# A change to a kernel

A Trainium2 kernel in raw Bass. Each change is traced through the code before it is run; then its result is given, and at the end why.

## The inputs

From the reference program:

~~~python
D_MODEL = 1024
BATCH = 1
SEQ = 256
DEPTH = 1
DEC_BATCH = 1
DEC_SEQ = 32
PAST_LEN = 256
CHUNK = 64
EPS = 1e-6
D_POOL = D_MODEL // 2
POOL_WINDOWS = (2, 4, 8, 16)
POOL_GROUPS = len(POOL_WINDOWS)
POOL_GW = D_POOL // POOL_GROUPS
POOL_OUT_GW = D_MODEL // POOL_GROUPS
POOL_PAD = max(POOL_WINDOWS) - 1
D_CONV = D_MODEL // 2
CONV_WIDTH = 31
CONV_PAD = CONV_WIDTH - 1
N_EXPERTS = 32
TOP_K = 4
D_FF = D_MODEL
SWIGLU_LIMIT = 7.0
SWIGLU_ALPHA = 1.702
D_IN = D_POOL + 2 * D_CONV
kernel_name = "hybrid_pool_conformer_moe_stream_step"
_drawn_inputs = setup_inputs
def setup_inputs(seed: int = 0) -> dict:
    key = jax.random.key(seed)
    ks = jax.random.split(key, 32)
    f32 = jnp.float32
    def nrm(k, shape, scale):
        return jax.random.normal(k, shape, f32) * scale
    D = D_MODEL
    return {
        "x_prompt": nrm(ks[0], (BATCH, SEQ, D), 1.0),
        "x_sample": nrm(ks[1], (DEC_BATCH, DEC_SEQ, D), 1.0),
        "state_pool": nrm(ks[2], (DEPTH, DEC_BATCH, POOL_PAD, D_POOL), 1.0),
        "state_conv": nrm(ks[3], (DEPTH, DEC_BATCH, CONV_PAD, D_CONV), 1.0),
        "c_prompt": nrm(ks[4], (BATCH, D), 1.0),
        "c_sample": nrm(ks[5], (DEC_BATCH, D), 1.0),
        "norm1_g": 1.0 + nrm(ks[6], (DEPTH, D), 0.02),
        "norm2_g": 1.0 + nrm(ks[7], (DEPTH, D), 0.02),
        "final_g": 1.0 + nrm(ks[8], (D,), 0.02),
        "w_ada": nrm(ks[9], (DEPTH, D, 6 * D), 0.3 * D ** -0.5),
        "b_ada": nrm(ks[10], (DEPTH, 6 * D), 0.02),
        "w_in": nrm(ks[11], (DEPTH, D, D_IN), D ** -0.5),
        "pool_w": nrm(ks[12], (DEPTH, POOL_GROUPS, POOL_GW, POOL_OUT_GW), POOL_GW ** -0.5),
        "pool_scale": 1.0 + nrm(ks[13], (DEPTH, D), 0.02),
        "conv_dw": nrm(ks[14], (DEPTH, CONV_WIDTH, D_CONV), CONV_WIDTH ** -0.5),
        "conv_b": nrm(ks[15], (DEPTH, D_CONV), 0.02),
        "conv_ln_g": 1.0 + nrm(ks[16], (DEPTH, D_CONV), 0.02),
        "conv_ln_b": nrm(ks[17], (DEPTH, D_CONV), 0.02),
        "conv_w_out": nrm(ks[18], (DEPTH, D_CONV, D), D_CONV ** -0.5),
        "gate_w": nrm(ks[19], (DEPTH, D, 2 * D), D ** -0.5),
        "gate_b": nrm(ks[20], (DEPTH, 2 * D), 0.02),
        "w_out": nrm(ks[21], (DEPTH, D, D), D ** -0.5),
        "router_w": nrm(ks[22], (DEPTH, D, N_EXPERTS), D ** -0.5),
        "router_b": nrm(ks[23], (DEPTH, N_EXPERTS), 0.01),
        "exp_w_gate": nrm(ks[24], (DEPTH, N_EXPERTS, D, D_FF), D ** -0.5),
        "exp_b_gate": nrm(ks[25], (DEPTH, N_EXPERTS, D_FF), 0.01),
        "exp_w_up": nrm(ks[26], (DEPTH, N_EXPERTS, D, D_FF), D ** -0.5),
        "exp_b_up": nrm(ks[27], (DEPTH, N_EXPERTS, D_FF), 0.01),
        "exp_w_down": nrm(ks[28], (DEPTH, N_EXPERTS, D_FF, D), D_FF ** -0.5),
        "exp_b_down": nrm(ks[29], (DEPTH, N_EXPERTS, D), 0.01),
    }
def setup_inputs(seed=0):
    import zlib
    import numpy as np
    out = dict(_drawn_inputs(seed))
    spreads = {}
    factors = {'state_pool': 3.946,
     'norm2_g': 4.665,
     'final_g': 8.887,
     'pool_scale': 7.116,
     'conv_b': 8.0,
     'conv_ln_g': 8.0,
     'conv_ln_b': 8.0,
     'gate_b': 8.0,
     'router_b': 4.356,
     'exp_b_gate': 31.609,
     'exp_b_up': 32.96,
     'exp_b_down': 64.0}
    for name, (base, spread) in spreads.items():
        noise = np.random.default_rng([zlib.crc32(name.encode()), seed]).standard_normal(out[name].shape)
        drawn = base * np.exp(spread * noise) if base else spread * noise
        out[name] = __import__('jax').numpy.asarray(drawn.astype(out[name].dtype))
    for name, factor in factors.items():
        out[name] = (out[name] * factor).astype(out[name].dtype)
    return out
~~~

## The kernel

This version passes the check below. Parts that the changes do not touch are left out, as marked.

~~~python
from contextlib import ExitStack
import concourse.bass as bass
from concourse import mybir
F32 = mybir.dt.float32
I32 = mybir.dt.int32
ALU = mybir.AluOpType
ACT = mybir.ActivationFunctionType
AX = mybir.AxisListType.X
P = 128
D = 1024
KD = D // P
NP_TOK, NS_TOK = 256, 32
TOK = NP_TOK + NS_TOK
TT = 3
ROWS = [P, P, NS_TOK]
EPS = 1e-6
WINDOWS = (2, 4, 8, 16)
POOL_PAD = max(WINDOWS) - 1
WIDTH = 31
CONV_PAD = WIDTH - 1
DC = D // 2
CT = DC // P
E = 32
TOPK = 4
LIMIT = 7.0
FAR = 3.4028234e38
ALPHA = 1.702
SLOTS = 64
MAX_ITEMS_E = -(-TOK // SLOTS)
MAX_ITEMS = E + TOPK * TOK // SLOTS
N_TAB = MAX_ITEMS + 2
HALF = 512
PSEG = [(POOL_PAD, 0, NP_TOK), (2 * POOL_PAD + NP_TOK, NP_TOK, NS_TOK)]
CSEG = [(CONV_PAD, 0, NP_TOK), (2 * CONV_PAD + NP_TOK, NP_TOK, NS_TOK)]
PEXT = TOK + 2 * POOL_PAD
CEXT = TOK + 2 * CONV_PAD
CW = CEXT - CONV_PAD
RING = 12
SLOT = 2 * D
PIECES = 12
FRONT = ([("ada", 0, k) for k in range(KD)] + [("in", c, 0) for c in (4, 2, 5, 3, 0, 1)]
         + [piece for c in range(8) for piece in (("gate", c, 0), ("ada", 1 + c // 4, 2 * c % 8), ("ada", 1 + c // 4, 2 * c % 8 + 1))]
         + [("pool", 0, 0)] + [("conv", h, 0) for h in range(2)] + [("out", q, h) for h in range(2) for q in range(2)])
N_FRONT = len(FRONT)
F_END = -(-N_FRONT // RING) * RING
USES = [len([f for f in range(N_FRONT) if f % RING == s]) for s in range(RING)]
CONV_SPLIT = 18
STATES_AT, MEAN_AT, VAR_AT = (1, 2), 5, 7
LAST_ORDER = (0, 2, 1)
OUT_ORDER = (0, 2, 1)
WO_BANK = ((4, 5), (7, 4), (6, 6))
H2T_BANK = ((0, 1), (0, 1), (2, 3))
C_N1, C_GB, C_PS, C_CB, C_LG, C_LB, N_COLS = 0, 8, 24, 32, 36, 40, 44
def build(nc, x_prompt, x_sample, state_pool, state_conv, c_prompt, c_sample, norm1_g, norm2_g, final_g,
# ... lines 55 to 57 left out
    with ExitStack() as ctx:
        def sb(name, shape, dt=F32):
            return ctx.enter_context(nc.sbuf_tensor(name, shape, dt))
        def sem(name):
            return ctx.enter_context(nc.semaphore(name))
# ... lines 63 to 65 left out
        ident = sb("ident", [P, P])
        before = sb("before", [P, P])
        ones = sb("ones", [P, P])
        slot_no = sb("slot_no", [P, 2, SLOTS])
        ada_sel = sb("ada_sel", [12, 12, 32])
        bada = sb("bada", [12, HALF])
        n2rows = sb("n2rows", [64, HALF])
        stage = sb("stage", [N_COLS, P])
        c_stage = sb("c_stage", [2 * KD, P])
        c_cols = sb("c_cols", [P, 2 * KD])
        cols = sb("cols", [P, N_COLS])
        dwc = sb("dwc", [P, CT, 32])
        biases = sb("biases", [P, 2, D])
        rw = sb("rw", [P, KD, E])
        rb = sb("rb", [1, E])
        cT = sb("cT", [P, KD, 32])
        csig = sb("csig", [P, 16])
        shc = sb("shc", [P, 2 * KD])
        scc = sb("scc", [P, 2 * KD])
# ... lines 85 to 99 left out
        def view(start, *shape):
            n = 1
            for s in shape:
                n *= s
            a = arena[:, start:start + n]
            if len(shape) == 2:
                a = a.rearrange("p (a b) -> p a b", b=shape[1])
            return a
        hT = view(0, KD, TOK)
# ... lines 109 to 114 left out
        rows = view(12276, 3, HALF)
# ... lines 116 to 145 left out
        bank = [ctx.enter_context(nc.psum_tensor(f"bank{i}", [P, HALF], F32)) for i in range(8)]
        slot_ld = [sem(f"slot_ld{s}") for s in range(RING)]
        piece_used = sem("piece_used")
        x_ld = sem("x_ld")
        c_ld = sem("c_ld")
        cols_ld = sem("cols_ld")
        cT1 = sem("cT1")
        c_cols_ready = sem("c_cols_ready")
        dw_ld = sem("dw_ld")
        st_ld = sem("st_ld")
        ada_ld = sem("ada_ld")
        n2_ld = sem("n2_ld")
        router_ld = sem("router_ld")
# ... lines 159 to 169 left out
        cols_ready = sem("cols_ready")
        csig_ready = sem("csig_ready")
        cT_ready = sem("cT_ready")
        dwT = sem("dwT")
        dw_ready = sem("dw_ready")
        stT = sem("stT")
        hist_ready = sem("hist_ready")
        xT = sem("xT")
        xT_ev = sem("xT_ev")
        ada_mm = sem("ada_mm")
        rows_ready = sem("rows_ready")
        modT = sem("modT")
        mod_ready = sem("mod_ready")
        hT_ready = sem("hT_ready")
        in_mm = sem("in_mm")
        in_ev = sem("in_ev")
        sig_ready = sem("sig_ready")
        u_ready = sem("u_ready")
# ... lines 188 to 199 left out
        zeroed = sem("zeroed")
# ... lines 201 to 264 left out
        stored = sem("stored")
        mod_rows = nc.dram_tensor("mod_rows", (2, 2, 2 * D), F32, kind="Internal").ap()
        wada_v = w_ada[0].rearrange("(k p) n -> k p n", p=P)
        win_v = w_in[0].rearrange("(k p) n -> p k n", p=P)
        gate_v = gate_w[0].rearrange("(k p) n -> p k n", p=P)
        poolw_v = pool_w[0].rearrange("g c o -> c g o")
        convw_v = conv_w_out[0].rearrange("(k p) n -> p k n", p=P)
# ... lines 272 to 275 left out
        def front_piece(f):
            kind, a, b = FRONT[f]
            slot = ring[:, f % RING, :]
            if kind == "ada":
                return wada_v[b][:, 4 * HALF * a:4 * HALF * (a + 1)], slot
            if kind in ("in", "gate"):
                src = win_v if kind == "in" else gate_v
                return src[:, :, 256 * a:256 * (a + 1)], slot.rearrange("p (k n) -> p k n", k=KD)
            if kind == "pool":
                return poolw_v, slot[:, 0:D].rearrange("p (k n) -> p k n", k=CT)
            if kind == "conv":
                return convw_v[:, :, HALF * a:HALF * (a + 1)], slot.rearrange("p (k n) -> p k n", k=CT)
            return (wout_v[:, 4 * a:4 * a + 4, HALF * b:HALF * (b + 1)], slot.rearrange("p (k n) -> p k n", k=4))
        def front_ready(eng, f):
            eng.wait_ge(slot_ld[f % RING], 16 * (f // RING + 1))
        first_of = {}
        for f, (kind, a, b) in enumerate(FRONT):
            first_of.setdefault((kind, a), f)
        ada_piece = {(a, b): f for f, (kind, a, b) in enumerate(FRONT) if kind == "ada"}
        pool_stage = [biases[0:POOL_PAD, 0, 0:DC], biases[0:CONV_PAD, 0, DC:D]]
        dw_stage = biases[0:WIDTH, 1, 0:DC]
        out_stage = [biases[0:POOL_PAD, 1, DC:D], biases[0:POOL_PAD, 1, 0:DC],
                     biases[0:CONV_PAD, 0, DC:D], biases[0:CONV_PAD, 0, 0:DC]]
        def last_bank(t, hh):
            return bank[5][32 * hh:32 * hh + 32, :] if t == 2 else bank[(6, 3)[t] + hh][:, :]
        def turned(eng, i, t, half):
            eng.wait_ge(h2T_mm, 2 * i + 1 + half)
            r = ROWS[t]
            src = bank[H2T_BANK[t][half]][:, 0:4 * r].rearrange("p (k n) -> p k n", n=r)
            dst = h2T_s[:, 4 * half:4 * half + 4, :] if t == 2 else h2T[:, 4 * half:4 * half + 4, P * t:P * (t + 1)]
            if half == 0:
                nc.scalar.activation(dst, src, ACT.Copy).then_inc(h2T_ev[0], 1)
            else:
                nc.vector.tensor_copy(dst, src).then_inc(h2T_ev[1], 1)
        block = ctx.enter_context(nc.Block())
        @block.sync
        def _(sp):
            sp.dma_start(x[:, 0:2, :], x_prompt[0].rearrange("(t p) d -> p t d", p=P)).then_inc(x_ld, 16)
            sp.dma_start(x[0:NS_TOK, 2, :], x_sample[0]).then_inc(x_ld, 16)
            for f in range(N_FRONT):
                if f >= RING:
                    sp.wait_ge(piece_used, f - RING + 1)
                src, dst = front_piece(f)
                sp.dma_start(dst, src).then_inc(slot_ld[f % RING], 16)
            def expert(e, last_use):
                for i in range(PIECES):
                    sp.wait_ge(piece_used, last_use(i))
                    w = (wg_v, wu_v, wd_v)[i // 4]
                    sp.dma_start(ring[:, i, :].rearrange("p (k n) -> p k n", k=2),
                                 w[e][:, 2 * (i % 4):2 * (i % 4) + 2, :]).then_inc(slot_ld[i], 16)
            expert(0, lambda i: max(f for f in range(N_FRONT) if f % RING == i) + 1)
            sp.wait_ge(base_ready, 1)
            with sp.Fori(1, E) as e:
                at = sp.value_load(base_i[0:1, bass.ds(e, 1)], min_val=1, max_val=MAX_ITEMS)
                expert(e, lambda i: at * PIECES + (F_END - PIECES + i + 1))
            sp.dma_start(fgb, final_g.rearrange("(a d) -> a d", a=1).broadcast_to([P, D])).then_inc(fg_ld, 16)
            for i, t in enumerate(LAST_ORDER):
                sp.wait_ge(y_ready, i + 1)
                dst = y_sample[0] if t == 2 else y_prompt[0, P * t:P * (t + 1), :]
                sp.dma_start(dst, ybuf[0:ROWS[t], t, :]).then_inc(stored, 16)
            sp.wait_ge(stored, 16 * (4 + TT))
        @block.gpsimd
        def _(pool):
            g = nc.gpsimd
            n = [0]
            def step(ins):
                n[0] += 1
                ins.then_inc(chain_p, 1)
                pool.wait_ge(chain_p, n[0])
# ... lines 345 to 363 left out
            for w in range(CT):
                pool.wait_ge(pu_ready, w + 1)
                if w == 0:
                    pool.wait_ge(hist_ready, 1)
                    pool.wait_ge(mod_ready, 2)
                src = up_ext[:, w, :]
                for d in range(w + 1):
                    lo = (1 << (d + 1)) - 1
# ... lines 372 to 396 left out
            with pool.Fori(1, items) as n_i:
                e = pool.value_load(owner_i[0:1, bass.ds(n_i, 1)], min_val=0, max_val=E - 1)
                for i in range(PIECES):
                    pool.wait_ge(slot_ld[i], (e + (USES[i] + 1)) * 16)
                    pool.sem_inc(weights_ready, 1)
        @block.scalar
        def _(act):
            a = nc.scalar
            for at, src in ((0, c_prompt[0]), (KD, c_sample[0])):
                act.dma_start(c_stage[at:at + KD, :], src.rearrange("(k p) -> k p", p=P)).then_inc(c_ld, 16)
            small = [(C_N1, norm1_g[0], 8), (C_GB, gate_b[0], 16), (C_PS, pool_scale[0], 8), (C_CB, conv_b[0], 4),
                     (C_LG, conv_ln_g[0], 4), (C_LB, conv_ln_b[0], 4)]
            for at, src, k in small:
                act.dma_start(stage[at:at + k, :], src.rearrange("(k p) -> k p", p=P)).then_inc(cols_ld, 16)
            act.dma_start(bada[:, :], b_ada[0].rearrange("(k n) -> k n", n=HALF)).then_inc(ada_ld, 16)
            act.dma_start(dw_stage, conv_dw[0]).then_inc(dw_ld, 16)
            act.dma_start(pool_stage[0], state_pool[0, 0]).then_inc(st_ld, 16)
            act.dma_start(pool_stage[1], state_conv[0, 0]).then_inc(st_ld, 16)
            act.wait_ge(c_cols_ready, 1)
            a.activation(csig[:, :], c_cols[:, :], ACT.Sigmoid).then_inc(csig_ready, 1)
            n2 = norm2_g[0].rearrange("(a j n) -> a j n", a=1, n=HALF)
            act.wait_ge(zeroed, 1)
            for j in range(2):
                for gg in range(2):
                    act.dma_start(n2rows[32 * j + gg:32 * j + gg + 1, :], n2[:, j, :]).then_inc(n2_ld, 16)
            act.dma_start(rw[:, :, :], router_w[0].rearrange("(k p) e -> p k e", p=P)).then_inc(router_ld, 16)
            act.dma_start(rb[:, :], router_b[0:1, :]).then_inc(router_ld, 16)
            act.wait_ge(x_ld, 32)
            for t in range(TT):
                r = ROWS[t]
                a.activation(view(2304 + D * t, D)[0:r, :], x[0:r, t, :], ACT.Square,
                             accum_out=stat[0:r, t:t + 1]).then_inc(ssq, 1)
            act.wait_ge(mean2, 1)
            a.activation(stat[:, 4:7], stat[:, 8:11], ACT.Sqrt).then_inc(sqrt_ready, 1)
            act.wait_ge(ada_mm, 1)
            a.activation(rows[:, 0, :], bank[4][:, :], ACT.Copy).then_inc(rows_ready, 1)
            act.wait_ge(stT, 1)
            act.wait_ge(xn_ready, 3)
            act.wait_ge(xT, KD)
            a.activation(up_ext[:, :, NP_TOK + POOL_PAD:NP_TOK + 2 * POOL_PAD],
                         bank[6][:, 0:CT * 32].rearrange("p (c n) -> p c n", n=32)[:, :, 0:POOL_PAD],
                         ACT.Copy).then_inc(hist_ready, 1)
            a.activation(uc_ext[:, :, NP_TOK + CONV_PAD:NP_TOK + 2 * CONV_PAD],
                         bank[6][:, 128:128 + CT * 32].rearrange("p (c n) -> p c n", n=32)[:, :, 0:CONV_PAD],
                         ACT.Copy).then_inc(hist_ready, 1)
            for n in range(12):
                if n in (0, 1, 4, 5):
# ... lines 444 to 453 left out
            for n in range(2 * KD):
# ... lines 455 to 462 left out
                elif n == STATES_AT[1] + 1:
                    for i, dst in enumerate((new_pool_p, new_pool_s, new_conv_p, new_conv_s)):
                        act.wait_ge(out_ev, i + 1)
                        act.dma_start(dst[0, 0], out_stage[i]).then_inc(stored, 16)
                elif n == MEAN_AT:
                    act.wait_ge(mean_mm, 1)
                    act.wait_ge(u_ready, CT)
                    a.activation(ln_mean, bank[6][:, 0:CW], ACT.Copy, scale=1.0 / DC).then_inc(mean_ready, 1)
                    act.wait_ge(cen_ready, 1)
                    a.activation(tmp[:, :, :], yc[:, :, :], ACT.Square).then_inc(sq_ready, 1)
                elif n == 9:
                    act.wait_ge(ada_mm, 2)
                    a.activation(rows[:, 1, :], bank[4][:, :], ACT.Copy).then_inc(rows_ready, 1)
                    act.wait_ge(rows_ready, 2)
                    for j in range(4):
                        act.dma_start(mod_rows[0][:, HALF * j:HALF * (j + 1)], rows[32 * j:32 * j + 2, 1, :]) \
                            .then_inc(rows_out[0], 16)
# ... lines 480 to 482 left out
                elif n == VAR_AT + 1:
                    act.wait_ge(yn_ready, 1)
                    for c in range(CT):
                        a.activation(tmp[:, c, :], yc[:, c, :], ACT.Sigmoid, scale=cols[:, C_LG + c:C_LG + c + 1],
                                     bias=cols[:, C_LB + c:C_LB + c + 1]).then_inc(zsig_ready, 1)
            act.wait_ge(ada_mm, 3)
            a.activation(rows[:, 2, :], bank[5][:, :], ACT.Copy).then_inc(rows_ready, 1)
            def spread(buf, b, at, done):
                for gg, r in ((0, P), (1, NS_TOK)):
                    act.dma_start(buf[0:r, gg, :], mod_rows[b][gg:gg + 1, D * at:D * (at + 1)].broadcast_to([r, D])) \
                        .then_inc(done, 16)
            act.wait_ge(rows_out[0], 64)
            spread(g1b, 0, 0, spread_ld[0])
# ... lines 496 to 554 left out
        def _(dve):
            v = nc.vector
            n = [0]
            def step(ins):
                n[0] += 1
                ins.then_inc(chain_v, 1)
                dve.wait_ge(chain_v, n[0])
            def rstd(sums, count):
                ins = v.tensor_scalar(stat[:, 8:11], sums, 1.0 / D, EPS, ALU.mult, ALU.add)
                ins.then_inc(mean2, 1)
                dve.wait_ge(sqrt_ready, count)
                step(v.reciprocal(stat[:, 4:7], stat[:, 4:7]))
# ... lines 567 to 580 left out
            for k in range(KD):
                dve.wait_ge(xT, k + 1)
                v.tensor_copy(hT[:, k, :], bank[k % 4][:, 0:TOK]).then_inc(xT_ev, 1)
            dve.wait_ge(colT, 1)
            v.tensor_copy(cols[:, :], bank[5][:, 0:N_COLS]).then_inc(cols_ready, 1)
            dve.wait_ge(cols_ready, 1)
            v.memset(uc_ext[:, :, 0:CONV_PAD], 0.0).then_inc(hist0_ready, 1)
            dve.wait_ge(const, 7)
            v.reciprocal(invc[:, :, :], invc[:, :, :]).then_inc(mod_ready, 1)
            dve.wait_ge(modT, 1)
            modv = bank[7][:, :].rearrange("p (r j m) -> p j r m", r=4, m=32)
            four = "p (j r g) -> p j r g"
            step(v.tensor_copy(shc[:, :].rearrange(four, j=2, g=2), modv[:, 0:2, :, 0:2]))
            step(v.tensor_copy(scc[:, :].rearrange(four, j=2, g=2), modv[:, 2:4, :, 0:2]))
            for gg in range(2):
                s = scc[:, :].rearrange("p (k g) -> p g k", g=2)[:, gg, :]
                ins = v.scalar_tensor_tensor(out=s, in0=s, scalar=1.0, in1=cols[:, C_N1:C_N1 + KD],
                                             op0=ALU.add, op1=ALU.mult)
                step(ins) if gg == 0 else ins.then_inc(mod_ready, 1)
            dve.wait_ge(mod_ready, 2)
            dve.wait_ge(xT_ev, KD)
            for k in range(KD):
                for gg, (t0, m) in enumerate(((0, NP_TOK), (NP_TOK, NS_TOK))):
                    ins = v.tensor_scalar(hT[:, k, t0:t0 + m], hT[:, k, t0:t0 + m], scc[:, 2 * k + gg:2 * k + gg + 1],
                                          shc[:, 2 * k + gg:2 * k + gg + 1], ALU.mult, ALU.add)
                ins.then_inc(hT_ready, 1)
            dve.wait_ge(dwT, 1)
            dve.wait_ge(const, 7)
            v.tensor_copy(dwc[:, :, 0:WIDTH], bank[5][:, 0:CT * 32].rearrange("p (c n) -> p c n", n=32)[:, :, 0:WIDTH]) \
# ... lines 610 to 613 left out
            def glu(tiles):
                for c in tiles:
                    m_in = c + 2 if c < 2 else c + 4
                    dve.wait_ge(in_mm, m_in + 1)
                    dve.wait_ge(sig_ready, c + 1)
                    for c0, t0, m in CSEG:
                        ins = v.tensor_tensor(uc_ext[:, c, c0:c0 + m], bank[m_in % 4][:, t0:t0 + m],
                                              sig_g[:, c, t0:t0 + m], ALU.mult)
                    ins.then_inc(u_ready, 1)
# ... lines 623 to 667 left out
            dve.wait_ge(act_c_ready, 1)
            dve.wait_ge(out_ev, 4)
            v.memset(h2[:, 2, :], 0.0).then_inc(h2_zero, 1)
            dve.wait_ge(rows_ready, 3)
            dve.wait_ge(n2_ld, 64)
            v.scalar_tensor_tensor(out=rows[0:64, 2, :], in0=rows[0:64, 2, :], scalar=1.0, in1=n2rows[:, :],
                                   op0=ALU.add, op1=ALU.mult).then_inc(a2rows, 1)
            dve.wait_ge(gate_ev, 2 * KD)
            for m in range(KD):
# ... lines 677 to 688 left out
            def add_output(t, hh, src, done):
                r, gg, cs = ROWS[t], t // 2, slice(HALF * hh, HALF * (hh + 1))
                part = view(13812 + HALF * hh, HALF)[0:r, :]
                v.tensor_tensor(part, src, g1b[0:r, gg, cs], ALU.mult).then_inc(wo_ev, 1)
                wo_reads[0] += 1
                dve.wait_ge(wo_ev, wo_reads[0])
                v.tensor_tensor(x[0:r, t, cs], x[0:r, t, cs], part, ALU.add).then_inc(done, 1)
# ... lines 696 to 726 left out
            def wide(ap):
                return ap.broadcast_to([P, TT, E])
# ... lines 729 to 763 left out
            def one_hot():
                for t in range(TT):
                    ins = v.tensor_scalar(oh[:, t, :], slot_no[:, 0, :], item_col[:, 0, t:t + 1], None, ALU.is_equal)
                ins.then_inc(oh_ready, 1)
# ... lines 768 to 796 left out
            def add_back(tiles, count):
                dve.wait_ge(scat_mm, count)
                for t in tiles:
                    r = ROWS[t]
                    for hh in range(2):
                        cs = slice(HALF * hh, HALF * (hh + 1))
                        src = bank[5][32 * hh:32 * hh + 32, :] if t == 2 else bank[6 + hh][:, :]
                        ins = v.tensor_tensor(acc[0:r, t, cs], acc[0:r, t, cs], src, ALU.add)
                ins.then_inc(scat_add, 1)
# ... lines 806 to 846 left out
            def last_results(i, t):
                r = ROWS[t]
                dve.wait_ge(last_mm, i + 1)
                for hh in range(2):
                    cs = slice(HALF * hh, HALF * (hh + 1))
                    v.tensor_tensor(acc[0:r, t, cs], last_bank(t, hh), g2b[0:r, t // 2, cs], ALU.mult).then_inc(last_mul, 1)
                for hh in range(2):
                    cs = slice(HALF * hh, HALF * (hh + 1))
                    dve.wait_ge(last_mul, 2 * i + hh + 1)
                    v.tensor_tensor(x[0:r, t, cs], x[0:r, t, cs], acc[0:r, t, cs], ALU.add).then_inc(x3_ready, 1)
            def finish(i, t):
                r = ROWS[t]
                dve.wait_ge(ssq3, 2 * i + 2)
                step(v.tensor_tensor(stat[:, t:t + 1], stat[:, 18 + t:19 + t], stat[:, 21 + t:22 + t], ALU.add))
                v.tensor_scalar(stat[:, 8 + t:9 + t], stat[:, t:t + 1], 1.0 / D, EPS, ALU.mult, ALU.add).then_inc(mean2, 1)
                dve.wait_ge(sqrt_ready, 2 + TT + i)
                step(v.reciprocal(stat[:, 4 + t:5 + t], stat[:, 4 + t:5 + t]))
                if i == 0:
                    dve.wait_ge(fg_ld, 16)
                v.scalar_tensor_tensor(out=ybuf[0:r, t, :], in0=x[0:r, t, :], scalar=stat[0:r, 4 + t:5 + t],
                                       in1=fgb[0:r, :], op0=ALU.mult, op1=ALU.mult).then_inc(y_ready, 1)
# ... lines 868 to 873 left out
        def _(pe):
            mm, tr = nc.tensor.matmul, nc.tensor.transpose
            def keep_warm(count, out, src):
                for _ in range(count):
                    mm(out, ident[:, :], src, start=True, stop=True)
# ... lines 879 to 881 left out
            def modulation(b, out, ks, used_before=0):
                for k in ks:
                    f = ada_piece[(b, k)]
                    front_ready(pe, f)
                    for j in range(4):
                        ins = mm(out[32 * j:32 * j + 32, :], cT[:, k, :], ring[:, f % RING, HALF * j:HALF * (j + 1)],
                                 start=(k == 0), stop=(k == KD - 1), skip_group_check=True)
                        if k == ks[0] and j == 0 and used_before:
                            ins.then_inc(piece_used, used_before)
                    ins.then_inc(ada_mm if k == KD - 1 else piece_used, 1)
                    if k == KD - 3:
                        for j in range(4):
                            mm(out[32 * j:32 * j + 32, :], ada_sel[:, 4 * b + j, :], bada[:, :], start=False, stop=False,
                               skip_group_check=True)
            pe.wait_ge(cT_ready, 1)
            modulation(0, bank[4], range(0, 4))
            pe.wait_ge(xn_ready, TT)
            for k in range(KD):
                if k >= 4:
                    pe.wait_ge(xT_ev, k - 3)
                for t in range(TT):
                    r = ROWS[t]
                    ins = tr(bank[k % 4][:, P * t:P * t + r], h2[0:r, t, P * k:P * (k + 1)], ident[0:r, 0:r])
                ins.then_inc(xT, 1)
            modulation(0, bank[4], range(4, 5))
            pe.wait_ge(ada_ld, 16)
            modulation(0, bank[4], range(5, 6))
            pe.wait_ge(c_cols_ready, 1)
            pe.wait_ge(cols_ld, 16 * 6)
            tr(bank[5][:, 0:N_COLS], stage[:, :], ident[0:N_COLS, 0:N_COLS]).then_inc(colT, 1)
            modulation(0, bank[4], range(6, KD))
            pe.wait_ge(rows_ready, 1)
            for r in range(4):
                ins = tr(bank[7][:, P * r:P * (r + 1)], rows[:, 0, P * r:P * (r + 1)], ident[:, :])
            ins.then_inc(modT, 1)
            pe.wait_ge(xT_ev, KD)
            keep_warm(3, bank[3][:, :], rows[:, 0, :])
            pe.wait_ge(xT_ev, KD)
            for n in range(12):
                f = first_of[("in", (4, 2, 5, 3, 0, 1)[n // 2])]
                w = front_piece(f)[1]
                front_ready(pe, f)
                if n >= 4:
                    m = n - 4
                    if m in (0, 1, 4, 5):
                        pe.wait_ge(sig_ready, (m if m < 2 else m - 2) + 1)
                    elif m < 8:
                        pe.wait_ge(u_ready, (m - 2 if m < 4 else m - 4) + 1)
                for k in range(KD):
                    if n == 0:
                        pe.wait_ge(hT_ready, k + 1)
                    ins = mm(bank[n % 4][:, 0:TOK], w[:, k, P * (n % 2):P * (n % 2 + 1)], hT[:, k, :],
                             start=(k == 0), stop=(k == KD - 1))
                    if k == 0 and n % 2 == 0:
                        ins.then_inc(piece_used, 1)
                ins.then_inc(in_mm, 1)
                if n == 1:
                    pe.wait_ge(cols_ready, 1)
                    pe.wait_ge(dw_ld, 16)
                    for c in range(CT):
                        ins = tr(bank[5][:, 32 * c:32 * c + WIDTH], dw_stage[:, P * c:P * (c + 1)], ident[0:WIDTH, 0:WIDTH])
                    ins.then_inc(dwT, 1)
                    pe.wait_ge(st_ld, 32)
                    for c in range(CT):
                        tr(bank[6][:, 32 * c:32 * c + POOL_PAD], pool_stage[0][:, P * c:P * (c + 1)], ident[0:POOL_PAD, 0:POOL_PAD])
                    for c in range(CT):
                        ins = tr(bank[6][:, 128 + 32 * c:128 + 32 * c + CONV_PAD], pool_stage[1][:, P * c:P * (c + 1)],
                                 ident[0:CONV_PAD, 0:CONV_PAD])
                    ins.then_inc(stT, 1)
            for n in range(2 * KD):
                f = first_of[("gate", n // 2)]
                w = front_piece(f)[1]
# ... lines 954 to 958 left out
                for k in range(KD):
                    ins = mm(bank[n % 4][:, 0:TOK], w[:, k, P * (n % 2):P * (n % 2 + 1)], hT[:, k, :],
                             start=(k == 0), stop=(k == KD - 1))
                    if k == 0 and n in (0, 8):
                        ins.then_inc(piece_used, 1)
                ins.then_inc(gate_mm, 1)
                if n % 2:
# ... lines 966 to 968 left out
                    modulation(b, bank[3 + b], range(n % 8 - 1, n % 8 + 1), used_before=1)
                if n in STATES_AT:
                    pe.wait_ge(hist_ready, 2)
                    pe.wait_ge(mod_ready, 2)
                    pe.wait_ge(u_ready, 4)
                    pe.wait_ge(pu_ready, 4)
                    src, width, r = ((up_ext, PEXT, POOL_PAD), (uc_ext, CEXT, CONV_PAD))[n - STATES_AT[0]]
# ... lines 976 to 1020 left out
            def piece(hh, k):
                f = first_of[("out", 0)] + 2 * hh + k // 4
                front_ready(pe, f)
                return front_piece(f)[1][:, k % 4, :]
            def out_half(t, hh, used_before):
                for k in range(KD):
                    w = piece(hh, k)
                    if t == 0 and hh == 0:
                        pe.wait_ge(merged_ready, k + 1)
                    ins = mm(bank[WO_BANK[t][hh]][:, :], merged[:, k, P * t:P * (t + 1)], w, start=(k == 0), stop=(k == KD - 1))
                    if k == 0 and used_before:
                        ins.then_inc(piece_used, used_before)
                ins.then_inc(wo_mm, 1)
            def turn(i, t):
                r = ROWS[t]
                pe.wait_ge(h2_ready, i + 1)
                for half in range(2):
                    if t == 1:
                        pe.wait_ge(h2T_ev[half], 1)
                    for k in range(4 * half, 4 * half + 4):
                        ins = tr(bank[H2T_BANK[t][half]][:, r * (k % 4):r * (k % 4 + 1)], h2[0:r, t, P * k:P * (k + 1)],
                                 ident[0:r, 0:r])
                        if t == 1 and k == 0:
                            ins.then_inc(piece_used, 2 + F_END - N_FRONT - 1)
                    ins.then_inc(h2T_mm, 1)
            pe.wait_ge(rows_ready, 3)
            out_half(0, 0, 1)
            out_half(0, 1, 0)
            for k in range(0, KD, 2):
# ... lines 1050 to 1062 left out
            def logits(i, t):
                r = ROWS[t]
                out = bank[6][0:r, E * t:E * (t + 1)]
                for half in range(2):
                    pe.wait_ge(h2T_ev[half], i + 1)
                for k in range(KD):
                    lhs = h2T[:, k, P * t:P * t + r] if t < 2 else h2T_s[:, k, :]
                    mm(out, lhs, rw[:, k, :], start=(k == 0), stop=False)
                return mm(out, ones[0:1, 0:r], rb[:, :], start=False, stop=True)
# ... lines 1072 to 1095 left out
            def gather(n_next, before_used=None):
                pe.wait_ge(oh_ready, n_next + 1)
                if not isinstance(n_next, int):
                    pe.wait_ge(xg_ev, n_next)
                for t in range(TT):
                    for hh in range(2):
                        ins = mm(bank[0][64 * hh:64 * hh + 64, :], oh[:, t, :],
                                 h2[:, t, HALF * hh:HALF * (hh + 1)], start=(t == 0), stop=(t == TT - 1),
                                 skip_group_check=True)
                        if t == 0 and hh == 0 and before_used:
                            ins.then_inc(before_used, 1)
                ins.then_inc(xg_mm, 1)
            def turn_tokens(n_next):
                pe.wait_ge(xg_ev, n_next + 1)
                for j in range(4):
                    ins = tr(bank[1][:, P * j:P * (j + 1)], xg[:, P * j:P * (j + 1)], ident[:, :])
                ins.then_inc(xgT_mm, 1)
# ... lines 1113 to 1127 left out
            def bias(out, row, before_used=None):
                for hh in range(2):
                    ins = mm(out[64 * hh:64 * hh + 64, :], mine[:, :],
                             bias_table[:, row, HALF * hh:HALF * (hh + 1)], start=True, stop=False, skip_group_check=True)
                    if hh == 0 and before_used:
                        ins.then_inc(before_used, 1)
            def half_of(buf, k):
                return buf[:, P * (k % 4) + 64 * (k // 4):P * (k % 4) + 64 * (k // 4) + 64]
            def scatter(tiles, group, before_used=None):
                if not isinstance(group, int):
                    pe.wait_ge(scat_add, group + 1)
                for t in tiles:
                    for hh in range(2):
                        out = bank[5][32 * hh:32 * hh + 32, :] if t == 2 else bank[6 + hh][:, :]
                        ins = mm(out, ohwT[64 * hh:64 * hh + 64, P * t:P * t + ROWS[t]],
                                 ysb[64 * hh:64 * hh + 64, :], start=True, stop=True, skip_group_check=True)
                        if hh == 0 and t == tiles[0] and before_used:
                            ins.then_inc(before_used, 1)
                ins.then_inc(scat_mm, 1)
# ... lines 1147 to 1176 left out
                def turn_ohw():
                    pe.wait_ge(ohw_ready, n + 1)
                    pe.wait_ge(xgT_ev, n + 2)
                    for t in range(TT):
                        ins = tr(bank[1][:, P * t:P * (t + 1)], ohw[:, t, :], ident[:, :])
                    ins.then_inc(ohwT_mm, 1)
# ... lines 1183 to 1192 left out
_INS = ["x_prompt", "x_sample", "state_pool", "state_conv", "c_prompt", "c_sample", "norm1_g", "norm2_g", "final_g",
# ... lines 1194 to 1196 left out
_OUTS = [(1, 256, 1024), (1, 32, 1024), (1, 1, 15, 512), (1, 1, 30, 512), (1, 1, 15, 512), (1, 1, 30, 512)]
def kernel(**inputs):
# ... lines 1199 to 1204 left out
    for name in _INS:
        a = _np.ascontiguousarray(inputs[name])
        arrays[f"in_{name}"] = a
        args.append(nc.dram_tensor(f"in_{name}", a.shape, _mybir.dt.from_np(a.dtype), kind="ExternalInput").ap())
    for i, shape in enumerate(_OUTS):
        args.append(nc.dram_tensor(f"out_{i}", shape, _mybir.dt.float32, kind="ExternalOutput").ap())
# ... lines 1211 to 1214 left out
~~~

## The check

Each version is built for the chip and then run in the instruction-level simulator with its race detector on. The run must end, and the outputs must be finite and agree with the reference within bounds. A version can fail by a data race, a semaphore race, a deadlock, NaN or inf, wrong values, a read of memory that it has not written, or a refusal by the build. The simulator fills memory that was never written with NaN and refuses most reads of bytes that still belong to an earlier tile.

## Change 1, to the kernel above

~~~diff
--- before.py
+++ after.py
@@ -38,7 +38,8 @@
 RING = 12
 SLOT = 2 * D
 PIECES = 12
-FRONT = ([("ada", 0, k) for k in range(KD)] + [("in", c, 0) for c in (4, 2, 5, 3, 0, 1)]
+FRONT = ([("mod1", 0, i) for i in range(2)] + [("in", c, 0) for c in (4, 2)]
+         + [("mod1", g, i) for g in range(1, 4) for i in range(2)] + [("in", c, 0) for c in (5, 3, 0, 1)]
          + [piece for c in range(8) for piece in (("gate", c, 0), ("ada", 1 + c // 4, 2 * c % 8), ("ada", 1 + c // 4, 2 * c % 8 + 1))]
          + [("pool", 0, 0)] + [("conv", h, 0) for h in range(2)] + [("out", q, h) for h in range(2) for q in range(2)])
 N_FRONT = len(FRONT)
@@ -265,6 +266,7 @@
         stored = sem("stored")
         mod_rows = nc.dram_tensor("mod_rows", (2, 2, 2 * D), F32, kind="Internal").ap()
         wada_v = w_ada[0].rearrange("(k p) n -> k p n", p=P)
+        wada_cols = w_ada[0].rearrange("(k p) n -> p k n", p=P)
         win_v = w_in[0].rearrange("(k p) n -> p k n", p=P)
         gate_v = gate_w[0].rearrange("(k p) n -> p k n", p=P)
         poolw_v = pool_w[0].rearrange("g c o -> c g o")
@@ -276,6 +278,8 @@
         def front_piece(f):
             kind, a, b = FRONT[f]
             slot = ring[:, f % RING, :]
+            if kind == "mod1":
+                return wada_cols[:, :, 256 * (4 * b + a):256 * (4 * b + a + 1)], slot.rearrange("p (k n) -> p k n", k=KD)
             if kind == "ada":
                 return wada_v[b][:, 4 * HALF * a:4 * HALF * (a + 1)], slot
             if kind in ("in", "gate"):
@@ -310,6 +314,16 @@
         block = ctx.enter_context(nc.Block())
         @block.sync
         def _(sp):
+            small = [(stage[at:at + k, :], src.rearrange("(k p) -> k p", p=P), cols_ld) for at, src, k in
+                     ((C_N1, norm1_g[0], 8), (C_GB, gate_b[0], 16), (C_PS, pool_scale[0], 8), (C_CB, conv_b[0], 4),
+                      (C_LG, conv_ln_g[0], 4), (C_LB, conv_ln_b[0], 4))]
+            small += [(dw_stage, conv_dw[0], dw_ld), (pool_stage[0], state_pool[0, 0], st_ld),
+                      (pool_stage[1], state_conv[0, 0], st_ld)]
+            n2 = norm2_g[0].rearrange("(a j n) -> a j n", a=1, n=HALF)
+            small += [(n2rows[32 * j + gg:32 * j + gg + 1, :], n2[:, j, :], n2_ld) for j in range(2) for gg in range(2)]
+            small += [(rw[:, :, :], router_w[0].rearrange("(k p) e -> p k e", p=P), router_ld),
+                      (rb[:, :], router_b[0:1, :], router_ld)]
+            sp.wait_ge(zeroed, 1)
             sp.dma_start(x[:, 0:2, :], x_prompt[0].rearrange("(t p) d -> p t d", p=P)).then_inc(x_ld, 16)
             sp.dma_start(x[0:NS_TOK, 2, :], x_sample[0]).then_inc(x_ld, 16)
             for f in range(N_FRONT):
@@ -317,6 +331,8 @@
                     sp.wait_ge(piece_used, f - RING + 1)
                 src, dst = front_piece(f)
                 sp.dma_start(dst, src).then_inc(slot_ld[f % RING], 16)
+                for dst, src, done in small[3 * (f - 1):3 * f] if f else []:
+                    sp.dma_start(dst, src).then_inc(done, 16)
             def expert(e, last_use):
                 for i in range(PIECES):
                     sp.wait_ge(piece_used, last_use(i))
@@ -365,7 +381,7 @@
                 pool.wait_ge(pu_ready, w + 1)
                 if w == 0:
                     pool.wait_ge(hist_ready, 1)
-                    pool.wait_ge(mod_ready, 2)
+                    pool.wait_ge(mod_ready, 1)
                 src = up_ext[:, w, :]
                 for d in range(w + 1):
                     lo = (1 << (d + 1)) - 1
@@ -404,23 +420,10 @@
             a = nc.scalar
             for at, src in ((0, c_prompt[0]), (KD, c_sample[0])):
                 act.dma_start(c_stage[at:at + KD, :], src.rearrange("(k p) -> k p", p=P)).then_inc(c_ld, 16)
-            small = [(C_N1, norm1_g[0], 8), (C_GB, gate_b[0], 16), (C_PS, pool_scale[0], 8), (C_CB, conv_b[0], 4),
-                     (C_LG, conv_ln_g[0], 4), (C_LB, conv_ln_b[0], 4)]
-            for at, src, k in small:
-                act.dma_start(stage[at:at + k, :], src.rearrange("(k p) -> k p", p=P)).then_inc(cols_ld, 16)
             act.dma_start(bada[:, :], b_ada[0].rearrange("(k n) -> k n", n=HALF)).then_inc(ada_ld, 16)
-            act.dma_start(dw_stage, conv_dw[0]).then_inc(dw_ld, 16)
-            act.dma_start(pool_stage[0], state_pool[0, 0]).then_inc(st_ld, 16)
-            act.dma_start(pool_stage[1], state_conv[0, 0]).then_inc(st_ld, 16)
             act.wait_ge(c_cols_ready, 1)
             a.activation(csig[:, :], c_cols[:, :], ACT.Sigmoid).then_inc(csig_ready, 1)
-            n2 = norm2_g[0].rearrange("(a j n) -> a j n", a=1, n=HALF)
             act.wait_ge(zeroed, 1)
-            for j in range(2):
-                for gg in range(2):
-                    act.dma_start(n2rows[32 * j + gg:32 * j + gg + 1, :], n2[:, j, :]).then_inc(n2_ld, 16)
-            act.dma_start(rw[:, :, :], router_w[0].rearrange("(k p) e -> p k e", p=P)).then_inc(router_ld, 16)
-            act.dma_start(rb[:, :], router_b[0:1, :]).then_inc(router_ld, 16)
             act.wait_ge(x_ld, 32)
             for t in range(TT):
                 r = ROWS[t]
@@ -428,8 +431,12 @@
                              accum_out=stat[0:r, t:t + 1]).then_inc(ssq, 1)
             act.wait_ge(mean2, 1)
             a.activation(stat[:, 4:7], stat[:, 8:11], ACT.Sqrt).then_inc(sqrt_ready, 1)
-            act.wait_ge(ada_mm, 1)
-            a.activation(rows[:, 0, :], bank[4][:, :], ACT.Copy).then_inc(rows_ready, 1)
+            for g in range(4):
+                act.wait_ge(ada_mm, g + 1)
+                if g >= 2:
+                    act.wait_ge(modT, g - 1)
+                cs = slice(256 * (g % 2), 256 * (g % 2) + 256)
+                a.activation(rows[0:64, 0, cs], bank[4][0:64, cs], ACT.Copy).then_inc(rows_ready, 1)
             act.wait_ge(stT, 1)
             act.wait_ge(xn_ready, 3)
             act.wait_ge(xT, KD)
@@ -471,9 +478,9 @@
                     act.wait_ge(cen_ready, 1)
                     a.activation(tmp[:, :, :], yc[:, :, :], ACT.Square).then_inc(sq_ready, 1)
                 elif n == 9:
-                    act.wait_ge(ada_mm, 2)
+                    act.wait_ge(ada_mm, 5)
                     a.activation(rows[:, 1, :], bank[4][:, :], ACT.Copy).then_inc(rows_ready, 1)
-                    act.wait_ge(rows_ready, 2)
+                    act.wait_ge(rows_ready, 5)
                     for j in range(4):
                         act.dma_start(mod_rows[0][:, HALF * j:HALF * (j + 1)], rows[32 * j:32 * j + 2, 1, :]) \
                             .then_inc(rows_out[0], 16)
@@ -485,7 +492,7 @@
                     for c in range(CT):
                         a.activation(tmp[:, c, :], yc[:, c, :], ACT.Sigmoid, scale=cols[:, C_LG + c:C_LG + c + 1],
                                      bias=cols[:, C_LB + c:C_LB + c + 1]).then_inc(zsig_ready, 1)
-            act.wait_ge(ada_mm, 3)
+            act.wait_ge(ada_mm, 6)
             a.activation(rows[:, 2, :], bank[5][:, :], ACT.Copy).then_inc(rows_ready, 1)
             def spread(buf, b, at, done):
                 for gg, r in ((0, P), (1, NS_TOK)):
@@ -587,23 +594,22 @@
             v.memset(uc_ext[:, :, 0:CONV_PAD], 0.0).then_inc(hist0_ready, 1)
             dve.wait_ge(const, 7)
             v.reciprocal(invc[:, :, :], invc[:, :, :]).then_inc(mod_ready, 1)
-            dve.wait_ge(modT, 1)
-            modv = bank[7][:, :].rearrange("p (r j m) -> p j r m", r=4, m=32)
-            four = "p (j r g) -> p j r g"
-            step(v.tensor_copy(shc[:, :].rearrange(four, j=2, g=2), modv[:, 0:2, :, 0:2]))
-            step(v.tensor_copy(scc[:, :].rearrange(four, j=2, g=2), modv[:, 2:4, :, 0:2]))
-            for gg in range(2):
-                s = scc[:, :].rearrange("p (k g) -> p g k", g=2)[:, gg, :]
-                ins = v.scalar_tensor_tensor(out=s, in0=s, scalar=1.0, in1=cols[:, C_N1:C_N1 + KD],
-                                             op0=ALU.add, op1=ALU.mult)
-                step(ins) if gg == 0 else ins.then_inc(mod_ready, 1)
-            dve.wait_ge(mod_ready, 2)
             dve.wait_ge(xT_ev, KD)
-            for k in range(KD):
-                for gg, (t0, m) in enumerate(((0, NP_TOK), (NP_TOK, NS_TOK))):
-                    ins = v.tensor_scalar(hT[:, k, t0:t0 + m], hT[:, k, t0:t0 + m], scc[:, 2 * k + gg:2 * k + gg + 1],
-                                          shc[:, 2 * k + gg:2 * k + gg + 1], ALU.mult, ALU.add)
-                ins.then_inc(hT_ready, 1)
+            for g in range(4):
+                dve.wait_ge(modT, g + 1)
+                modv = bank[7][:, 128 * (g % 2):128 * (g % 2) + 128].rearrange("p (k m) -> p k m", k=2)
+                step(v.tensor_copy(shc[:, 4 * g:4 * g + 4].rearrange("p (k g) -> p k g", k=2), modv[:, :, 0:2]))
+                for gg in range(2):
+                    ins = v.scalar_tensor_tensor(out=scc[:, 4 * g:4 * g + 4].rearrange("p (k g) -> p g k", k=2)[:, gg, :],
+                                                 in0=modv[:, :, 32 + gg], scalar=1.0, in1=cols[:, C_N1 + 2 * g:C_N1 + 2 * g + 2],
+                                                 op0=ALU.add, op1=ALU.mult)
+                    step(ins) if gg == 0 else ins.then_inc(mod_ready, 1)
+                dve.wait_ge(mod_ready, 2 + g)
+                for k in range(2 * g, 2 * g + 2):
+                    for gg, (t0, m) in enumerate(((0, NP_TOK), (NP_TOK, NS_TOK))):
+                        ins = v.tensor_scalar(hT[:, k, t0:t0 + m], hT[:, k, t0:t0 + m], scc[:, 2 * k + gg:2 * k + gg + 1],
+                                              shc[:, 2 * k + gg:2 * k + gg + 1], ALU.mult, ALU.add)
+                    ins.then_inc(hT_ready, 1)
             dve.wait_ge(dwT, 1)
             dve.wait_ge(const, 7)
             v.tensor_copy(dwc[:, :, 0:WIDTH], bank[5][:, 0:CT * 32].rearrange("p (c n) -> p c n", n=32)[:, :, 0:WIDTH]) \
@@ -668,7 +674,7 @@
             dve.wait_ge(act_c_ready, 1)
             dve.wait_ge(out_ev, 4)
             v.memset(h2[:, 2, :], 0.0).then_inc(h2_zero, 1)
-            dve.wait_ge(rows_ready, 3)
+            dve.wait_ge(rows_ready, 6)
             dve.wait_ge(n2_ld, 64)
             v.scalar_tensor_tensor(out=rows[0:64, 2, :], in0=rows[0:64, 2, :], scalar=1.0, in1=n2rows[:, :],
                                    op0=ALU.add, op1=ALU.mult).then_inc(a2rows, 1)
@@ -894,7 +900,34 @@
                             mm(out[32 * j:32 * j + 32, :], ada_sel[:, 4 * b + j, :], bada[:, :], start=False, stop=False,
                                skip_group_check=True)
             pe.wait_ge(cT_ready, 1)
-            modulation(0, bank[4], range(0, 4))
+            pe.wait_ge(ada_ld, 16)
+            def modulation1(g):
+                cs = slice(256 * (g % 2), 256 * (g % 2) + 256)
+                if g:
+                    pe.wait_ge(rows_ready, g)
+                for k in range(KD + 1):
+                    for i in range(2):
+                        f = FRONT.index(("mod1", g, i))
+                        if k == 0:
+                            front_ready(pe, f)
+                        out = bank[4][32 * i:32 * i + 32, cs]
+                        if k < KD:
+                            ins = mm(out, cT[:, k, :], front_piece(f)[1][:, k, :], start=(k == 0), stop=False,
+                                     skip_group_check=True)
+                        else:
+                            ins = mm(out, ada_sel[:, 2 * i + g // 2, :], bada[:, cs], start=False, stop=True,
+                                     skip_group_check=True)
+                ins.then_inc(ada_mm, 1)
+            def turn_modulation1(g):
+                pe.wait_ge(rows_ready, g + 1)
+                if g:
+                    pe.wait_ge(mod_ready, g + 1)
+                for c in range(2):
+                    at = 256 * (g % 2) + P * c
+                    ins = tr(bank[7][:, 128 * (g % 2) + 64 * c:128 * (g % 2) + 64 * c + 64], rows[0:64, 0, at:at + P],
+                             ident[0:64, 0:64])
+                ins.then_inc(modT, 1)
+            modulation1(0)
             pe.wait_ge(xn_ready, TT)
             for k in range(KD):
                 if k >= 4:
@@ -902,40 +935,43 @@
                 for t in range(TT):
                     r = ROWS[t]
                     ins = tr(bank[k % 4][:, P * t:P * t + r], h2[0:r, t, P * k:P * (k + 1)], ident[0:r, 0:r])
+                    if k == 0 and t == 0:
+                        ins.then_inc(piece_used, 2)
                 ins.then_inc(xT, 1)
-            modulation(0, bank[4], range(4, 5))
-            pe.wait_ge(ada_ld, 16)
-            modulation(0, bank[4], range(5, 6))
+            turn_modulation1(0)
             pe.wait_ge(c_cols_ready, 1)
             pe.wait_ge(cols_ld, 16 * 6)
             tr(bank[5][:, 0:N_COLS], stage[:, :], ident[0:N_COLS, 0:N_COLS]).then_inc(colT, 1)
-            modulation(0, bank[4], range(6, KD))
-            pe.wait_ge(rows_ready, 1)
-            for r in range(4):
-                ins = tr(bank[7][:, P * r:P * (r + 1)], rows[:, 0, P * r:P * (r + 1)], ident[:, :])
-            ins.then_inc(modT, 1)
             pe.wait_ge(xT_ev, KD)
-            keep_warm(3, bank[3][:, :], rows[:, 0, :])
-            pe.wait_ge(xT_ev, KD)
-            for n in range(12):
+            for g in range(4):
+                for n in range(4):
+                    f = first_of[("in", (4, 2)[n // 2])]
+                    front_ready(pe, f)
+                    for k in range(2 * g, 2 * g + 2):
+                        pe.wait_ge(hT_ready, k + 1)
+                        ins = mm(bank[n][:, 0:TOK], front_piece(f)[1][:, k, P * (n % 2):P * (n % 2 + 1)], hT[:, k, :],
+                                 start=(k == 0), stop=(k == KD - 1))
+                    if g == 3:
+                        ins.then_inc(in_mm, 1)
+                if g < 3:
+                    modulation1(g + 1)
+                    turn_modulation1(g + 1)
+            for n in range(4, 12):
                 f = first_of[("in", (4, 2, 5, 3, 0, 1)[n // 2])]
                 w = front_piece(f)[1]
                 front_ready(pe, f)
-                if n >= 4:
-                    m = n - 4
-                    if m in (0, 1, 4, 5):
-                        pe.wait_ge(sig_ready, (m if m < 2 else m - 2) + 1)
-                    elif m < 8:
-                        pe.wait_ge(u_ready, (m - 2 if m < 4 else m - 4) + 1)
+                m = n - 4
+                if m in (0, 1, 4, 5):
+                    pe.wait_ge(sig_ready, (m if m < 2 else m - 2) + 1)
+                else:
+                    pe.wait_ge(u_ready, (m - 2 if m < 4 else m - 4) + 1)
                 for k in range(KD):
-                    if n == 0:
-                        pe.wait_ge(hT_ready, k + 1)
                     ins = mm(bank[n % 4][:, 0:TOK], w[:, k, P * (n % 2):P * (n % 2 + 1)], hT[:, k, :],
                              start=(k == 0), stop=(k == KD - 1))
                     if k == 0 and n % 2 == 0:
-                        ins.then_inc(piece_used, 1)
+                        ins.then_inc(piece_used, 8 if n == 4 else 1)
                 ins.then_inc(in_mm, 1)
-                if n == 1:
+                if n == 4:
                     pe.wait_ge(cols_ready, 1)
                     pe.wait_ge(dw_ld, 16)
                     for c in range(CT):
@@ -969,7 +1005,7 @@
                     modulation(b, bank[3 + b], range(n % 8 - 1, n % 8 + 1), used_before=1)
                 if n in STATES_AT:
                     pe.wait_ge(hist_ready, 2)
-                    pe.wait_ge(mod_ready, 2)
+                    pe.wait_ge(mod_ready, 5)
                     pe.wait_ge(u_ready, 4)
                     pe.wait_ge(pu_ready, 4)
                     src, width, r = ((up_ext, PEXT, POOL_PAD), (uc_ext, CEXT, CONV_PAD))[n - STATES_AT[0]]
@@ -1043,7 +1079,7 @@
                         if t == 1 and k == 0:
                             ins.then_inc(piece_used, 2 + F_END - N_FRONT - 1)
                     ins.then_inc(h2T_mm, 1)
-            pe.wait_ge(rows_ready, 3)
+            pe.wait_ge(rows_ready, 6)
             out_half(0, 0, 1)
             out_half(0, 1, 0)
             for k in range(0, KD, 2):
~~~

### Trace

1. Hunks in diff order.
 - FRONT: eight ("ada", 0, k) pieces become eight ("mod1", g, i) pieces mixed with the "in" pieces; ring slots, `slot_ld`, `piece_used`.
 - `wada_cols` view and a "mod1" branch in `front_piece`.
 - sync: waits `zeroed`, then takes over the small loads (`cols_ld`, `dw_ld`, `st_ld`, `n2_ld`, `router_ld`), three after each piece from f=1.
 - gpsimd: `mod_ready` wait 2 becomes 1.
 - scalar: small loads removed; one `rows` copy becomes four of 64 x 256; `ada_mm`, `rows_ready` and `modT` counts shift.
 - vector: modulation in four groups (`shc`, `scc`, `hT`, bank 7, `mod_ready` up to 5); `rows_ready` 3 becomes 6.
 - tensor: `modulation1`, `turn_modulation1`, `piece_used` bumps of 2 and 8, removed `keep_warm`, first four "in" outputs done in K groups; the dw/state transposes move from `if n == 1` to `if n == 4`; `mod_ready` 2 becomes 5, `rows_ready` 3 becomes 6.

2. Do the FRONT counts still match? Old: 8+6+24+1+2+4 = 45. New: 2+2+6+4 = 14, then 24+7, again 45. N_FRONT, F_END = 48 and USES are unchanged. f0,1 are mod1 group 0; f2,3 are in 4 and 2; f4..9 are mod1 groups 1 to 3; f10..13 are in 5, 3, 0, 1.
 `piece_used`: +2 at the first transpose (f0,1), +8 at n=4 (10 in all, f0..f9), +1 at n=6, 8, 10 (13), +1 at gate n=0 (14). The old count at gate n=0 was 7+6+1 = 14. Each bump sits on a matmul issued after the last reader of its pieces, and the Trainium skill states that matmuls complete in program order. Sync needs `piece_used` >= 1 for f=12, >= 2 for f=13 and >= 3 for f=14, all reachable without a cycle through the ring.

3. Layout of the modulation. Piece (g, i) takes columns 256*(4i+g) of w_ada: i=0 is shift, i=1 is scale. Its bias row is (4i+g)//2 = 2i + g//2 at offset 256*(g%2), which is `ada_sel[:, 2 * i + g // 2, :]` with `bada[:, cs]`. The slot view is 8 x 256 = 2048 = SLOT. Outputs go to bank 4, partitions 0:32 and 32:64. The transposed block of 64 columns has shift at 0:2 and scale at 32:34, matching `modv[:, :, 0:2]` and `modv[:, :, 32 + gg]`. `shc` index 4g+2c+gg equals 2k+gg for k = 2g+c. The values agree with the old formula. The fused operation has one PSUM tensor input, which is legal.

4. Does the `first_mm` of group g+1 harm bank 4? The groups are sequential, and `modulation1(g)` waits `rows_ready` >= g, so the scalar copy has left the bank. The two i outputs lie in different quadrants, whose bits are independent. Closed by `pe.wait_ge(rows_ready, g)`.

5. Are `rows` and bank 7 reused too early? Scalar's copy at g=2 waits `modT` >= 1, at g=3 >= 2, so the transposes that read the same half are done. `turn_modulation1(g)` waits `mod_ready` >= g+1. After the reciprocal gives 1, group g-1 gives g+1, so vector has finished reading bank 7. `rows_ready` totals 4+1+1 = 6, `ada_mm` 4+1+1 = 6, `mod_ready` 5; the altered waits agree.

6. Does gpsimd lose an order by waiting `mod_ready` 1? The reciprocal of `invc` gives the first increment, and vector's queue is FIFO. `pu_ready` follows the pool input products, which need every `hT_ready`. Closed.

7. Do the small loads come in time? There are 6+3+4+2 = 15, spread after f=1..5, none behind a `piece_used` wait. `zeroed` precedes them all, so the `n2rows` order holds. The producer of `zeroed` is left out.

8. Grouped "in" products. Banks 0..3 hold one open accumulation each; bank 4 and bank 7 work in between touches other banks. At g=0 tensor waits `hT_ready` 1 and 2, which vector gives after `modT` 1. Tensor then runs `modulation1(1)` and `turn_modulation1(1)`; scalar gives `rows_ready` 2 after `ada_mm` 2. The last trip, g=3, raises `in_mm` to 4. No cycle in this part.

9. The moved transposes. Does anything before n=4 in tensor's program need `stT` or `dwT`? At n=4, m=0, the top of the loop has `pe.wait_ge(sig_ready, (m if m < 2 else m - 2) + 1)`, that is `sig_ready` >= 1. Only after that wait and the eight matmuls does `if n == 4:` issue the state transposes ending in `ins.then_inc(stT, 1)`.
 On scalar, the program after the four row copies is `act.wait_ge(stT, 1)`, then the two history copies, then `for n in range(12): if n in (0, 1, 4, 5):`. The body is left out, but the printed scalar code from the block's start to that loop contains no `sig_ready` increment.

10. Could another engine raise `sig_ready`? Its value is the sigmoid of a product in PSUM: `glu` on vector waits `sig_ready` and multiplies by `sig_g`. GpSimd cannot read PSUM. Vector after `hT` stops at `dve.wait_ge(dwT, 1)`, which is also issued only in the n=4 block, so vector could not help either. The loop over n in (0, 1, 4, 5) matches the gate halves in banks 0 and 1, so scalar is the producer, after `stT`.

11. The cycle with numbers: tensor has `in_mm` = 4 and waits `sig_ready` >= 1; scalar waits `stT` >= 1 with `rows_ready` = 4; vector waits `dwT` >= 1 after `hT_ready` = 8. Tensor's queue cannot pass the wait to reach the transposes. Before the change the block stood at n == 1, where no `sig_ready` wait had yet been met. This holds on every schedule.

12. The later counts (`rows_ready` 5 and 6, `mod_ready` 5) are consistent but lie behind the stall. No race was found in the code that runs earlier. Forecast: the run should stop with tensor at n=4 and scalar at the `stT` wait, a deadlock certain on every schedule.

Verdict before the run: it deadlocks (chance of passing: 3 in 100).

### Result

The version deadlocked.

~~~text
DeadlockException: Deadlock detected!
simulate(): machine quiescent with 5 timeline(s) still parked — deadlock:
  Core 0: ACT waits for PE, PE waits for ACT.
  The program has branches, so an instruction said to be still to come may never run.
  Core 0: ACT is stuck at I-482 (EventSemaphore, just before kernel.py:443): stT (Sem139) is 0 and must be >= 1. PE I-1693 (Matmult, kernel.py:984) would add 1, but comes 21 instructions after I-1670, where PE is stuck.
  Core 0: PE is stuck at I-1670 (EventSemaphore, just before kernel.py:969): sig_ready (Sem150) is 0 and must be >= 1. ACT I-486 (Activation, kernel.py:453) would add 1, but comes 4 instructions after I-482, where ACT is stuck; 3 more instructions would add to it.
  Core 0: DVE is stuck at I-770 (EventSemaphore, just before kernel.py:615): dwT (Sem137) is 0 and must be >= 1. PE I-1684 (Matmult, kernel.py:978) would add 1, but comes 13 instructions after I-1670, where PE is stuck.
  Core 0: PL is stuck at I-304 (EventSemaphore, just before kernel.py:389): pu_ready (Sem152) is 0 and must be >= 1. ACT I-499 (Activation, kernel.py:459) would add 1, but comes 13 instructions after I-482, where ACT is stuck; 3 more instructions would add to it.
  Core 0: SP is stuck at I-87 (DMACopy, kernel.py:333): piece_used (Sem112) is 2 and must be >= 3. PE I-1671 (Matmult, kernel.py:969) would add 8, but comes 1 instruction after I-1670, where PE is stuck; 44 more instructions would add to it.
~~~

## Trying a fix

Steps 9 to 11 found this: PE at I-1670 waits `sig_ready` >= 1, ACT at I-482 waits `stT`, DVE at I-770 waits `dwT`. A repair must issue both transpose groups before that wait; placed after the grouped products, they still follow `hT_ready` 8.

~~~diff
--- before.py
+++ after.py
@@ -957,4 +957,16 @@
                     modulation1(g + 1)
                     turn_modulation1(g + 1)
+            pe.wait_ge(cols_ready, 1)
+            pe.wait_ge(dw_ld, 16)
+            for c in range(CT):
+                ins = tr(bank[5][:, 32 * c:32 * c + WIDTH], dw_stage[:, P * c:P * (c + 1)], ident[0:WIDTH, 0:WIDTH])
+            ins.then_inc(dwT, 1)
+            pe.wait_ge(st_ld, 32)
+            for c in range(CT):
+                tr(bank[6][:, 32 * c:32 * c + POOL_PAD], pool_stage[0][:, P * c:P * (c + 1)], ident[0:POOL_PAD, 0:POOL_PAD])
+            for c in range(CT):
+                ins = tr(bank[6][:, 128 + 32 * c:128 + 32 * c + CONV_PAD], pool_stage[1][:, P * c:P * (c + 1)],
+                         ident[0:CONV_PAD, 0:CONV_PAD])
+            ins.then_inc(stT, 1)
             for n in range(4, 12):
                 f = first_of[("in", (4, 2, 5, 3, 0, 1)[n // 2])]
@@ -972,17 +984,4 @@
                         ins.then_inc(piece_used, 8 if n == 4 else 1)
                 ins.then_inc(in_mm, 1)
-                if n == 4:
-                    pe.wait_ge(cols_ready, 1)
-                    pe.wait_ge(dw_ld, 16)
-                    for c in range(CT):
-                        ins = tr(bank[5][:, 32 * c:32 * c + WIDTH], dw_stage[:, P * c:P * (c + 1)], ident[0:WIDTH, 0:WIDTH])
-                    ins.then_inc(dwT, 1)
-                    pe.wait_ge(st_ld, 32)
-                    for c in range(CT):
-                        tr(bank[6][:, 32 * c:32 * c + POOL_PAD], pool_stage[0][:, P * c:P * (c + 1)], ident[0:POOL_PAD, 0:POOL_PAD])
-                    for c in range(CT):
-                        ins = tr(bank[6][:, 128 + 32 * c:128 + 32 * c + CONV_PAD], pool_stage[1][:, P * c:P * (c + 1)],
-                                 ident[0:CONV_PAD, 0:CONV_PAD])
-                    ins.then_inc(stT, 1)
             for n in range(2 * KD):
                 f = first_of[("gate", n // 2)]
~~~

The moved transposes wait only for `cols_ready`, `dw_ld` and `st_ld`, none of which needs `sig_ready`, so ACT and DVE resume and raise it. Banks 5 and 6 are idle there, and every count stays as it was. The main risk is a second fault behind the stall, such as a left-out reader of the upper half of `rows[:, 0, :]`, which is no longer written, or a stale count in a left-out line. Passing is likely. Chance of passing: 84 in 100.

The patched version passed the check.

The run confirms that the four `sig_ready` increments become reachable once both transpose groups precede the n=4 wait; the patched version was not run on a chip. The patch cures the cycle. The try's "must issue both transpose groups before that wait" is stricter than the message: the cycle runs over `stT` alone, and in the printed lines tensor first needs vector's work after its `dwT` wait at n=6, for `u_ready` >= 1, so, with scalar's order kept, only the state transposes are shown to have to precede the n=4 wait. The forecast has "ACT and DVE resume and raise it"; the message names ACT for `sig_ready`, and DVE's `glu` waits on it. The `dw_ld` and `st_ld` waits now precede the n=4 products. After n == 1 of group g == 3 would be another place. The forecast's fear of a left-out reader of `rows` was a guess.

## Why change 1 failed

The deciding rule comes from the code and the message: two in-order streams each wait for an increment placed behind the other's wait, and neither queue can pass its wait. Before the change, the block stood at `if n == 1:`, ahead of any `sig_ready` wait, since those began at n=4. The message's cycle joins scalar and tensor alone; vector, GpSimd and sync were held up behind it and took no part in it. The same waits are in the program for the chip, so a chip would be expected to hang as well (not run).

The trace in hindsight. The forecast of a deadlock was right, and steps 9 to 11 decided it. Step 10 rested on left-out lines when it took scalar as the producer of `sig_ready`; the message settles that for scalar. Step 2's counts are consistent with `piece_used` 2 at the stop, the next bump being the 8 at n=4. Step 7 left the producer of `zeroed` open; the run got past it. The patched version leaves the later counts of step 12 unchanged and passes.

To carry over. When a block of work that raises semaphores is moved later in an engine's program, list the waits it now stands behind, and check whether the engine that satisfies each of them first waits, directly or through another engine, for a semaphore the block raises.
